# A change to a kernel

A Trainium2 kernel in raw Bass. Each change is traced through the code before it is run; then its result is given, and at the end why.

## The inputs

From the reference program:

~~~python
D_MODEL = 1024
BATCH = 1
SEQ = 256
DEPTH = 1
MEM_LEN = 256
EPS = 1e-5
GLA_HEADS = 4
GLA_WIDTH_V = D_MODEL // 2
GLA_DV = GLA_WIDTH_V // GLA_HEADS
GLA_DK = GLA_DV // 2
GLA_WIDTH_K = GLA_HEADS * GLA_DK
GLA_GATE_RANK = 16
GLA_TAU = 16.0
GLA_CHUNK = 64
SGU_WIDTH = D_MODEL // 2
SGU_GROUPS = 4
SGU_GROUP_DIM = SGU_WIDTH // SGU_GROUPS
SGU_CHUNK = 128
N_BRANCH = 2
OFF_Q = 0
OFF_K = OFF_Q + GLA_WIDTH_K
OFF_V = OFF_K + GLA_WIDTH_K
OFF_R = OFF_V + GLA_WIDTH_V
OFF_A = OFF_R + GLA_WIDTH_V
OFF_U = OFF_A + GLA_GATE_RANK
OFF_SV = OFF_U + SGU_WIDTH
OFF_G = OFF_SV + SGU_WIDTH
IN_COLS = OFF_G + N_BRANCH * D_MODEL
XATTN_HEADS = 4
XATTN_DH = D_MODEL // XATTN_HEADS
N_EXPERTS = 32
TOP_K = 4
D_FF_EXPERT = D_MODEL
SWIGLU_ALPHA = 1.702
SWIGLU_LIMIT = 7.0
MOE_BLOCK = 128
kernel_name = 'hybrid_gla_sgu_xattn_moe_layer'
_drawn_inputs = setup_inputs
def setup_inputs(seed: int = 0) -> dict:
    key = jax.random.key(seed)
    keys = iter(jax.random.split(key, 40))
    f32 = jnp.float32
    def nrm(shape, scale):
        return jax.random.normal(next(keys), shape, f32) * scale
    L = DEPTH
    return {
        'x': nrm((BATCH, SEQ, D_MODEL), 1.0),
        'mem': nrm((BATCH, MEM_LEN, D_MODEL), 1.0),
        'norm_mix_g': 1.0 + nrm((L, D_MODEL), 0.02),
        'w_in': nrm((L, D_MODEL, IN_COLS), D_MODEL ** -0.5),
        'gla_w_a2': nrm((L, GLA_GATE_RANK, GLA_WIDTH_K), GLA_GATE_RANK ** -0.5),
        'gla_b_a': nrm((L, GLA_WIDTH_K), 0.1),
        'gla_out_g': 1.0 + nrm((L, GLA_WIDTH_V), 0.02),
        'sgu_norm_g': 1.0 + nrm((L, SGU_WIDTH), 0.02),
        'sgu_norm_b': nrm((L, SGU_WIDTH), 0.02),
        'sgu_w': nrm((L, SGU_GROUPS, SGU_CHUNK, SGU_CHUNK), SGU_CHUNK ** -0.5),
        'sgu_b': 1.0 + nrm((L, SGU_GROUPS, SGU_CHUNK), 0.1),
        'w_proj_a': nrm((L, GLA_WIDTH_V, D_MODEL), GLA_WIDTH_V ** -0.5),
        'w_proj_b': nrm((L, SGU_WIDTH, D_MODEL), SGU_WIDTH ** -0.5),
        'w_mix_out': nrm((L, D_MODEL, D_MODEL), D_MODEL ** -0.5),
        'norm_x_g': 1.0 + nrm((L, D_MODEL), 0.02),
        'norm_mem_g': 1.0 + nrm((L, D_MODEL), 0.02),
        'w_xq': nrm((L, D_MODEL, D_MODEL), D_MODEL ** -0.5),
        'w_xk': nrm((L, D_MODEL, D_MODEL), D_MODEL ** -0.5),
        'w_xv': nrm((L, D_MODEL, D_MODEL), D_MODEL ** -0.5),
        'w_xo': nrm((L, D_MODEL, D_MODEL), D_MODEL ** -0.5),
        'norm_ffn_g': 1.0 + nrm((L, D_MODEL), 0.02),
        'w_router': nrm((L, D_MODEL, N_EXPERTS), D_MODEL ** -0.5),
        'b_router': nrm((L, N_EXPERTS), 0.01),
        'w_e1': nrm((L, N_EXPERTS, D_MODEL, 2 * D_FF_EXPERT), D_MODEL ** -0.5),
        'b_e1': nrm((L, N_EXPERTS, 2 * D_FF_EXPERT), 0.01),
        'w_e2': nrm((L, N_EXPERTS, D_FF_EXPERT, D_MODEL), D_FF_EXPERT ** -0.5),
        'b_e2': nrm((L, N_EXPERTS, D_MODEL), 0.01),
        'norm_final_g': 1.0 + nrm((D_MODEL,), 0.02),
    }
def setup_inputs(seed=0):
    import zlib
    import numpy as np
    out = dict(_drawn_inputs(seed))
    spreads = {}
    factors = {'sgu_norm_g': 2.738,
     'sgu_norm_b': 3.291,
     'norm_x_g': 5.209,
     'norm_mem_g': 3.605,
     'b_e1': 32.356,
     'b_e2': 37.381,
     'norm_final_g': 9.697,
     'norm_ffn_g': 4.334,
     'b_router': 8.0}
    for name, (base, spread) in spreads.items():
        noise = np.random.default_rng([zlib.crc32(name.encode()), seed]).standard_normal(out[name].shape)
        drawn = base * np.exp(spread * noise) if base else spread * noise
        out[name] = jnp.asarray(drawn.astype(out[name].dtype))
    for name, factor in factors.items():
        out[name] = (out[name] * factor).astype(out[name].dtype)
    return out
~~~

## The kernel

This version passes the check below. Parts that the changes do not touch are left out, as marked.

~~~python
from contextlib import ExitStack
import concourse.bass as bass
from concourse import mybir
P = 128
F32 = mybir.dt.float32
F32R = mybir.dt.float32r
I32 = mybir.dt.int32
U32 = mybir.dt.uint32
ALU = mybir.AluOpType
ACT = mybir.ActivationFunctionType
AX = mybir.AxisListType.X
EPS = 1e-5
T = 256
TT = T // P
D = 1024
DC = D // P
HALF = 512
# ... lines 18 to 20 left out
SGU_G = 4
XH, XDH = 4, 256
N_EXP, TOPK, LIMIT, ALPHA = 32, 4, 7.0, 1.702
SLOTS = 64
ROUNDS = T // SLOTS
VEXP = ROUNDS * N_EXP
# ... lines 27 to 36 left out
UNROLL = 4
GROUPS_OF_EXPERTS = N_EXP // UNROLL
# ... lines 39 to 50 left out
GROUPS = (["vecs"] + each("xT") + ["aL", "q", "k", "la", "v0", "v1", "r0", "r1", "sv0", "sv1", "wsT", "u0", "u1",
                                   "att0", "att1", "koT"] + each("memT")
          + ["ga00", "ga10", "kv0", "kv1", "kv2", "mix0", "mix1", "ga01", "ga11", "o0", "o1",
             "gb00", "gb10", "gb01", "gb11", "oT0", "oT1", "sboT0", "sboT1"]
          + each("ya") + each("yb") + ["kT0", "kT1"] + each("mT") + ["kT2", "kT3"]
# ... lines 56 to 62 stand in the diff
INDEX = {g: n for n, g in enumerate(GROUPS)}
N_BANKS = 8
def bank_of(group):
    return INDEX[group] % N_BANKS
BASE = bank_of("gT")
PUT_BANK, Y_BANK, GATHER_BANK = BASE, (BASE + 1) % N_BANKS, (BASE + 5) % N_BANKS
HIDDEN_BANKS = [(BASE + 6) % N_BANKS, (BASE + 7) % N_BANKS]
GATHER_BANK_USES = sum(n % N_BANKS == GATHER_BANK for n in range(INDEX["gT"]))
# ... lines 71 to 73 left out
def layer_program(nc, a, out):
    with ExitStack() as ctx:
        def sb(name, shape, dt=F32):
            return ctx.enter_context(nc.sbuf_tensor(name, shape, dt))
        def sem(name):
            return ctx.enter_context(nc.semaphore(name))
        ps = ctx.enter_context(nc.psum_tensor("ps", [P, N_BANKS, HALF], F32))
        raw = sb("raw", [P, N_RAW_SLOTS * PIECE_HALF])
        with ExitStack() as early:
            def early_sb(name, shape):
                return early.enter_context(nc.sbuf_tensor(name, shape, F32R))
            pairs = early_sb("pairs", [P, N_PAIR_SLOTS, 2, DC // 2, HALF])
            hT = early_sb("hT", [P, 2, DC, T])
            memT = early_sb("memT", [P, 2, DC, T])
        late = sb("late", [P, 2 * N_PAIR_SLOTS * PIECE_HALF + 4 * DC * T])
        with ExitStack() as early:
            def early_sb(name, shape, dt=F32):
                return early.enter_context(nc.sbuf_tensor(name, shape, dt))
            wa_parts = early_sb("wa_parts", [P, 2, DC, RANK], F32R)
            wa = early_sb("wa", [P, DC, RANK])
            wa2 = early_sb("wa2", [RANK, 2 * P])
# ... lines 95 to 101 stand in the diff
        same_half = sb("same_half", [P, P])
        rows = sb("rows", [P, TT, D])
        normed = sb("normed", [P, TT, D])
# ... lines 105 to 108 left out
        upper_r = ctx.enter_context(nc.sbuf_tensor("upper_r", [P, P], F32R))
        ones_r = ctx.enter_context(nc.sbuf_tensor("ones_r", [P, P], F32R))
        mask = ctx.enter_context(nc.sbuf_tensor("mask", [P, TT, N_EXP], F32R))
# ... lines 112 to 122 stand in the diff
        def carve(cols, p=P):
            v = shared[0:p, at[0]:at[0] + cols]
# ... lines 125 to 162 left out
        g_ffn = sgu_vectors[:, 0:D]
        b1_rows = shared[:, 8 * 1024:9 * 1024]
        side_rows = side.rearrange("p a b -> p (a b)")
        side_T = side.rearrange("p a b -> p (a b)").rearrange("p (c t) -> p c t", c=DC)
        at[0] = CHUNK
        table = cut(carve(TT * 160), TT, 160)
        gates = cut(carve(TT * VEXP), TT, VEXP)
        eq = carve(TT * TOPK * N_EXP).rearrange("p (t k e) -> p t k e", t=TT, k=TOPK)
        lg = cut(carve(TT * N_EXP), TT, N_EXP)
        gateT = carve(T, N_EXP)
        take = cut(carve(TT * SLOTS), TT, SLOTS)
# ... lines 174 to 186 left out
        trips = sb("trips", [1, 1], I32)
        top_i = sb("top_i", [P, TT, 8], U32)
        bank_filled = [sem(f"bank_filled{b}") for b in range(N_BANKS)]
        bank_emptied = [sem(f"bank_emptied{b}") for b in range(N_BANKS)]
# ... lines 191 to 193 left out
        names = """high_made low_made first_half_used wa_split high_by_scalar high_by_vector x_in0 x_in1 mem_in
            small_in wa_in wa2_in wsgu_in gsgu_in wr_in gffn_in gfin_in b1_in b2_in out_sent ident_made
            consts_made zeros_made eps_made x1_ss x2_ss f_ss wsgu_masked x_sq x_std x_rstd x_normed mem_sq
# ... lines 197 to 207 stand in the diff
            k = n % N_RAW_SLOTS
            return raw[:, k * PIECE_HALF:(k + 1) * PIECE_HALF]
# ... lines 210 to 213 left out
        def split_used(eng, m):
            if m % 2 == 0:
                eng.wait_ge(s["first_half_used"], m // 2 + 1)
# ... lines 217 to 240 left out
        def bank(group):
            return ps[:, bank_of(group), :]
        def filled(eng, group):
            eng.wait_ge(bank_filled[bank_of(group)], use_of(group))
        def emptied(eng, group):
            eng.wait_ge(bank_emptied[bank_of(group)], use_of(group))
# ... lines 247 to 356 left out
        def _(pool):
# ... lines 358 to 360 left out
            g.affine_select(out=ident[:], in_=ident[:], compare_op=ALU.not_equal, fill=1.0, base=0,
                            pattern=[[-1, P]], channel_multiplier=1).then_inc(s["ident_made"], 1)
# ... lines 363 to 374 left out
            g.memset(scan_keep[:].rearrange("p (n c) -> p n c", c=GLA_C)[:, :, 0:1], 0.0)
            g.affine_select(out=upper[:], in_=ones[:], compare_op=ALU.is_ge, fill=0.0, base=-1,
# ... lines 377 to 383 stand in the diff
            pool.wait_ge(s["consts_made"], 2)
            g.memset(keep_att[0:64, 64:128], 0.0).then_inc(s["consts_made"], 1)
            g.tensor_copy(ones_r[:], ones[:])
            g.tensor_copy(upper_r[:], upper[:]).then_inc(s["consts_made"], 1)
# ... lines 388 to 394 left out
            g.affine_select(out=w_sgu, in_=w_sgu, compare_op=ALU.is_ge, fill=0.0, base=0,
                            pattern=[[0, SGU_G], [-1, P]], channel_multiplier=1).then_inc(s["wsgu_masked"], 1)
            for m in range(2, HALVES):
                low_part(m)
# ... lines 399 to 405 stand in the diff
            A.preload_act_table(ACT.Sqrt)
            def squares(src, scratch, col, done):
                for t in range(TT):
                    A.activation(scratch[:, t, :], src[:, t, :], ACT.Square,
                                 accum_out=stat[:, col + t:col + t + 1]).then_inc(s[done], 1)
            def root(dst, src, width, ready, need, done):
                sc.wait_ge(s[ready], need)
                A.activation(dst, src, ACT.Sqrt, scale=1.0 / width, bias=eps).then_inc(s[done], 1)
            def half_squares(name, col, t, n, scratch):
                c = slice(n * HALF, (n + 1) * HALF)
                A.activation(scratch[:, t, c], rows[:, t, c], ACT.Square,
                             accum_out=stat[:, col + 2 * t + n:col + 2 * t + n + 1]).then_inc(s[name + "_sq"], 1)
# ... lines 418 to 422 left out
            split = [0]
# ... lines 424 to 434 left out
            def plain_T(prefix, t, k, dst):
                copy_out(f"{prefix}{t}{k}", dst[:, 4 * k:4 * k + 4, t * P:(t + 1) * P])
# ... lines 437 to 528 left out
            def norm_half(name, col, t, n, scratch=normed):
                emptied(sc, f"{name}{t}{n}")
                half_squares(name, col, t, n, scratch)
                if n == 1:
                    root(stat[:, col + 4 + t:col + 5 + t], stat[:, col + 4 + t:col + 5 + t], D, name + "_ss", t + 1,
                         name + "_std")
# ... lines 535 to 555 left out
            def soft(h):
                sc.wait_ge(s["s_neg"], h + 1)
                for t in range(TT):
                    A.activation(probs[:, h, t, :], bank(f"sc{h}")[:, t * T:(t + 1) * T], ACT.Exp, scale=XDH ** -0.5,
                                 bias=stat[:, 40 + 2 * h + t:41 + 2 * h + t],
# ... lines 561 to 566 left out
            high_parts("xo1", 0)
            soft(2)
            soft(3)
# ... lines 570 to 581 stand in the diff
                             bias=stat[:, 60 + t:61 + t], accum_out=stat[:, 88 + t:89 + t]).then_inc(s["gate_exp"], 1)
            def copy_gathered(need):
                sc.wait_ge(s["gather_filled"], need)
                by_part = gathered.rearrange("s (b i p) -> s b p i", b=W1_CHUNKS // 2, i=W1_SUB)
                in_rows = ps[:, GATHER_BANK, :].rearrange("s (b p i) -> s b p i", b=W1_CHUNKS // 2, i=W1_SUB)
                A.activation(by_part, in_rows, ACT.Copy).then_inc(s["gather_copied"], 1)
            def copy_gathered_T(need):
                sc.wait_ge(s["xeT_filled"], need)
                A.activation(xeT, ps[:, GATHER_BANK, :].rearrange("p (a b) -> p a b", a=4), ACT.Copy).then_inc(
                    s["xeT_made"], 1)
# ... lines 592 to 599 stand in the diff
                sc.wait_ge(s["putT_filled"], v + 1)
                A.activation(putT, ps[:, PUT_BANK, 0:TT * P].rearrange("p (a b) -> p a b", a=TT), ACT.Copy).then_inc(
                    s["putT_made"], 1)
                copy_gathered(v + 2)
                sc.wait_ge(s["actT_filled"], v + 1)
                A.activation(actT, ps[:, PUT_BANK, :].rearrange("p (a b) -> p a b", a=4), ACT.Copy).then_inc(
                    s["actT_made"], 1)
# ... lines 607 to 613 stand in the diff
            A.preload_act_table(ACT.Sqrt)
            for k in range(4):
                sc.wait_ge(s[f"y_added{k}"], n * UNROLL)
                half_squares("f", N_OUT, k // 2, k % 2, normed)
                if k % 2:
                    col = N_OUT + 4 + k // 2
                    root(stat[:, col:col + 1], stat[:, col:col + 1], D, "f_ss", k // 2 + 1, "f_std")
        @block.vector
        def _(ve):
            V = nc.vector
            def inv(col, n, std, done, need=1):
                ve.wait_ge(s[std], need)
                V.reciprocal(stat[:, col:col + n], stat[:, col:col + n]).then_inc(s[done], 1)
            def norm_tile(name, col, t, dst, done, squared, gain=None):
                ve.wait_ge(s[name + "_sq"], squared)
                ss = stat[:, col + 4 + t:col + 5 + t]
                V.tensor_tensor(ss, stat[:, col + 2 * t:col + 2 * t + 1], stat[:, col + 2 * t + 1:col + 2 * t + 2],
                                ALU.add).then_inc(s[name + "_ss"], 1)
                inv(col + 4 + t, 1, name + "_std", name + "_rstd", t + 1)
                ve.wait_ge(s[name + "_rstd"], t + 1)
                for n in range(2):
                    c = slice(n * HALF, (n + 1) * HALF)
                    if gain is None:
                        ins = V.tensor_scalar(dst[:, t, c], rows[:, t, c], ss, None, ALU.mult)
                    else:
                        ins = V.scalar_tensor_tensor(dst[:, t, c], rows[:, t, c], ss, gain[:, c], ALU.mult, ALU.mult)
                    ins.then_inc(s[done], 1)
# ... lines 641 to 651 left out
            def plain_T(prefix, t, k, dst):
                copy_out(f"{prefix}{t}{k}", dst[:, 4 * k:4 * k + 4, t * P:(t + 1) * P])
# ... lines 654 to 657 left out
            def scaled_T(prefix, t, k, dst, gain):
# ... lines 659 to 673 left out
                last.then_inc(bank_emptied[bank_of(group)], 1)
            ve.wait_ge(s["x_in1"], 16)
            V.tensor_tensor_reduce(normed[:, 1, :], rows[:, 1, :], rows[:, 1, :], 1.0, 0.0, ALU.mult, ALU.add,
                                   stat[:, N_X + 5:N_X + 6]).then_inc(s["x_sq"], 1)
# ... lines 678 to 684 stand in the diff
                    scaled_T("xT", t, k, hT, G_MIX)
            filled(ve, "aL")
            V.tensor_copy(aT[:], bank("aL")[0:RANK, 0:T]).then_inc(bank_emptied[bank_of("aL")], 1)
            filled(ve, "la")
            V.tensor_scalar(z[:, 0, :], bank("la")[:, 0:T], vecs[:, B_A:B_A + 1], None, ALU.add)
            V.tensor_scalar(z[:, 1, :], bank("la")[:, T:2 * T], vecs[:, B_A + 1:B_A + 2], None,
                            ALU.add).then_inc(bank_emptied[bank_of("la")], 1)
# ... lines 692 to 806 left out
            for g in TN:
# ... lines 808 to 815 left out
                V.tensor_tensor(normed[:, t, c], normed[:, t, c], side[:, t, c], ALU.add).then_inc(s["mixed"], 1)
# ... lines 817 to 820 left out
            for q in range(4):
                e = slice(N_EXP * q, N_EXP * (q + 1))
                V.tensor_copy(pick[e, :].rearrange("p (r e) -> p r e", r=ROUNDS),
                              ident[e, e].unsqueeze(1).to_broadcast([N_EXP, ROUNDS, N_EXP]))
            for q in range(2):
                h = slice(64 * q, 64 * q + 64)
# ... lines 827 to 832 stand in the diff
            for q in (1, 3):
                e = slice(N_EXP * q, N_EXP * (q + 1))
                last = V.tensor_tensor(b1_parts[e, :], b1_rows[e, :], b1_parts[e, :], ALU.subtract)
            last.then_inc(s["b1_split"], 1)
            def add_rows(name, t, n):
                group, c = f"{name}{t}{n}", slice(n * HALF, (n + 1) * HALF)
                filled(ve, group)
                V.tensor_tensor(rows[:, t, c], bank(group), rows[:, t, c], ALU.add).then_inc(
                    bank_emptied[bank_of(group)], 1)
# ... lines 842 to 856 left out
            def normalise(h):
# ... lines 858 to 860 left out
                V.tensor_tensor(probs[:, h], probs[:, h],
                                stat[:, 32 + 2 * h:34 + 2 * h].unsqueeze(2).to_broadcast([P, TT, T]),
                                ALU.mult).then_inc(bank_emptied[bank_of(f"sc{h}")], 1)
# ... lines 864 to 867 left out
            for h in range(0, XH, 2):
# ... lines 869 to 871 left out
                normalise(h + 1)
                probs_turned(h)
# ... lines 874 to 893 stand in the diff
                ve.wait_ge(s["top_made"], t + 1)
# ... lines 895 to 929 stand in the diff
            ve.wait_ge(s["cnt_sum"], 1)
            V.tensor_scalar(stat[0:1, 105:106], stat[0:1, 104:105], 1.0, float(GROUPS_OF_EXPERTS), ALU.add,
# ... lines 932 to 959 stand in the diff
            def add_scattered(experts):
                for t in range(TT):
                    for j in range(2):
                        k = 2 * t + j
                        c = slice(j * HALF, (j + 1) * HALF)
                        ve.wait_ge(s[f"scatter_filled{k}"], experts)
# ... lines 966 to 973 stand in the diff
                    last = V.tensor_scalar(put[:, t], slot_iota[:].unsqueeze(1).to_broadcast([P, 2, SLOTS]),
# ... lines 975 to 981 stand in the diff
                V.tensor_scalar(lin, ps[:, HIDDEN_BANKS[1], :], LIMIT, -LIMIT, ALU.min, ALU.max).then_inc(s["lin_made"], 1)
                ve.wait_ge(s["lin_made"], v + 1)
                V.scalar_tensor_tensor(lin, lin, 1.0, glu, ALU.add, ALU.mult).then_inc(s["lin_glu"], 1)
                ve.wait_ge(s["lin_glu"], v + 1)
                ve.wait_ge(s["sig_made"], v + 1)
# ... lines 987 to 992 stand in the diff
            add_scattered(n * UNROLL)
# ... lines 994 to 997 left out
        def _(pe):
            M = nc.tensor
            def start_group(group):
                if INDEX[group] >= N_BANKS:
                    pe.wait_ge(bank_emptied[bank_of(group)], use_of(group) - 1)
            def end_group(ins, group):
                ins.then_inc(bank_filled[bank_of(group)], 1)
            def transposes(group, blocks):
                start_group(group)
                for n, (src, rows_) in enumerate(blocks):
                    w = src.shape[0]
                    last = M.transpose(bank(group)[0:rows_, n * w:(n + 1) * w], src, ident[0:w, 0:w])
                end_group(last, group)
            def rows_T(prefix, t, k, src, ready, need):
                pe.wait_ge(s[ready], need)
                transposes(f"{prefix}{t}{k}", [(src[:, t, c * P:(c + 1) * P], P) for c in range(4 * k, 4 * k + 4)])
            PART_PRODUCTS = [(0, 0), (0, 1), (1, 0)]
            def has_half(name, half):
                pe.wait_ge(s["low_made"], 2 * PIECES.index(name) + half + 1)
            def rows_half(group, lhs, name, half, t):
                if half == 0:
                    start_group(group)
                w = pair(2 * PIECES.index(name) + half)
                for a, b in PART_PRODUCTS:
                    for c in range(DC // 2):
                        first, final = half == 0 and a + b + c == 0, half == 1 and a == 1 and c == DC // 2 - 1
                        last = M.matmul(bank(group), lhs[:, a, half * (DC // 2) + c, t * P:(t + 1) * P], w[:, b, c, :],
                                        start=first, stop=final, skip_group_check=True)
                if half == 1:
                    end_group(last, group)
                return last
# ... lines 1029 to 1037 left out
            def row_products_in_turn(prefix, suffix, lhs, name):
                for t in range(TT):
                    for half in range(2):
                        if t == 0:
                            has_half(name, half)
                        last = rows_half(f"{prefix}{t}{suffix}", lhs, name, half, t)
                        if half == 0 and t == TT - 1:
                            last.then_inc(s["first_half_used"], 1)
            def features_half(groups, name, half, rhs, made=None):
# ... lines 1047 to 1051 left out
                for n, group in enumerate(groups):
                    if half == 0:
                        start_group(group)
                    for i in range(2):
                        f = 2 * n + i
                        for b, a in PART_PRODUCTS:
                            for c in range(DC // 2):
                                first = half == 0 and i + a + b + c == 0
                                final = half == 1 and i == 1 and b == 1 and c == DC // 2 - 1
                                last = M.matmul(bank(group)[:, i * T:(i + 1) * T], w[:, b, c, f * P:(f + 1) * P],
                                                rhs[:, a, half * (DC // 2) + c, :], start=first, stop=final,
                                                skip_group_check=True)
                    if half == 1:
                        end_group(last, group)
                if half == 0:
                    last.then_inc(s["first_half_used"], 1)
# ... lines 1068 to 1074 stand in the diff
                rows_T("xT", t, k, normed, "x_normed", 2 * t + k + 1)
            pe.wait_ge(s["wa_split"], 2)
# ... lines 1077 to 1227 left out
            attend(1)
            probs_T(2)
# ... lines 1230 to 1283 stand in the diff
                         start=True, stop=False, skip_group_check=True)
            def chunk_arrived(i, c, step_is_first):
                if not step_is_first:
# ... lines 1287 to 1294 left out
            def scatter(experts, with_bias=()):
# ... lines 1296 to 1298 left out
                for t in range(TT):
                    for j in range(2):
                        q, k = slice(64 * j, 64 * j + 64), 2 * t + j
                        M.matmul(ps[:, SCATTER_BANKS[k], :], putT[q, t, :], y_rows[q, :], start=k not in with_bias,
                                 stop=True, skip_group_check=True).then_inc(s[f"scatter_filled{k}"], 1)
            def expert(i, k, step_is_first=False):
                v = i * UNROLL + k
                pe.wait_ge(s["pick_e_made"], v + 1)
# ... lines 1307 to 1312 stand in the diff
                    j0 = c // 2 * SLOTS
                    for part in range(W1_SUB):
                        w = w1_part(k * CHUNKS + c, part, step_is_first)
# ... lines 1316 to 1321 left out
                    last.then_inc(s["chunk_used"], 1)
                    if c == 0 and not step_is_first:
                        scatter(v)
# ... lines 1325 to 1332 stand in the diff
                last.then_inc(s["putT_filled"], 1)
                gather(v + 2)
# ... lines 1335 to 1341 left out
                for c in range(W2_CHUNKS):
                    c2 = k * CHUNKS + W1_CHUNKS + c
                    chunk_arrived(i, c2, step_is_first)
                    for part in range(W2_SUB):
                        w = w2_part(c2, part, step_is_first)
                        for j in range(2):
                            last = M.matmul(ps[64 * j:64 * j + 64, Y_BANK, :], actT[:, part, c * SLOTS:(c + 1) * SLOTS],
                                            w[:, j * HALF:(j + 1) * HALF], start=c + part == 0,
# ... lines 1350 to 1357 stand in the diff
            scatter(loop_count * UNROLL)
INPUTS = ["x", "mem", "norm_mix_g", "w_in", "gla_w_a2", "gla_b_a", "gla_out_g", "sgu_norm_g", "sgu_norm_b", "sgu_w",
# ... lines 1360 to 1372 left out
~~~

## The check

Each version is built for the chip and then run in the instruction-level simulator with its race detector on. The run must end, and the outputs must be finite and agree with the reference within bounds. A version can fail by a data race, a semaphore race, a deadlock, NaN or inf, wrong values, a read of memory that it has not written, or a refusal by the build. The simulator fills memory that was never written with NaN and refuses most reads of bytes that still belong to an earlier tile. The race detector takes semaphore waits and drains, with what follows from them, as order. Queue order serves between TensorE's matmuls and transposes, except in the row-tile case below; on another engine it does not order a compute instruction's write after an earlier compute instruction's read, whatever the distance. It also counts as data races, when nothing orders them, two engines on one PSUM bank and 32-partition quadrant, reads included; two matmuls from different row tiles of one tiling mode into one bank and quadrant; and two Pool instructions in which different Q7 cores both read or both write the same 16 partitions, the cores being counted from each operand's start partition. A wait on an engine's compute instruction covers its earlier compute instructions. Most reads of SBUF or PSUM bytes last written under another tensor's name are refused, padding included.

## Change 1, to the kernel above

~~~diff
--- before.py
+++ after.py
@@ -56,7 +56,7 @@
           + ["x100", "x110", "x101", "x111", "hT00", "hT01", "vm00", "vm10", "hT10", "hT11", "vm01", "vm11"]
           + ["xq0", "xq1", "xq2", "xq3", "sc0", "sc1", "pT0", "pT1", "sc2", "sc3", "ao0", "ao1", "pT2", "pT3",
              "ao2", "ao3"]
-          + ["x200", "x210", "x201", "x211", "hf00", "hf01", "lg0", "hf10", "hf11", "lg1", "pos", "gT"])
+          + ["x200", "x210", "x201", "hf00", "hf10", "x211", "hf01", "lg0", "lg1", "pos0", "pos1", "hf11", "gT"])
 HIGH_BY_SCALAR = ["xT01", "xT11", "memT01", "memT11", "oT0", "oT1", "sboT0", "sboT1", "mT00", "mT01", "mT10", "mT11", "hT01", "hT11",
                   "ao0", "ao1", "ao2", "ao3"]
 HIGH_BY_VECTOR = ["xT00", "xT10", "memT00", "memT10", "hT00", "hT10"]
@@ -95,7 +95,7 @@
             aT = early_sb("aT", [RANK, T])
             scan_keep = early_sb("scan_keep", [P, T])
             keep_att = early_sb("keep_att", [P, P])
-            vec_rows = early_sb("vec_rows", [30, P])
+            vec_rows = early_sb("vec_rows", [38, P])
         b1_parts = ctx.enter_context(nc.sbuf_tensor("b1_parts", [P, D], F32R))
         pick_e = ctx.enter_context(nc.sbuf_tensor("pick_e", [P, P], F32R))
         pick = sb("pick", [P, VEXP])
@@ -112,11 +112,11 @@
         ones = sb("ones", [P, P])
         slot_iota = sb("slot_iota", [P, SLOTS])
         exp_iota = sb("exp_iota", [P, N_EXP])
-        vecs = sb("vecs", [P, 30])
+        vecs = sb("vecs", [P, 38])
         wr = sb("wr", [P, DC, N_EXP])
         router_bias = sb("router_bias", [P, N_EXP])
         stat = sb("stat", [P, 192])
-        G_MIX, G_X, G_MEM, B_A, B_SGU = 0, 8, 16, 24, 26
+        G_MIX, G_X, G_MEM, B_A, B_SGU, G_FFN = 0, 8, 16, 24, 26, 30
         N_X, N_MEM, N_X1, N_X2, N_OUT, EPS_COL = 128, 136, 144, 152, 160, 191
         eps = stat[:, EPS_COL:EPS_COL + 1]
         at = [0]
@@ -197,11 +197,11 @@
             mem_std mem_rstd mem_normed z_abs z_exp z_ln logs_made cum_made cum_exp cum_neg_exp cum_diff
             rest_exp keys_made r_sig r_gate sv_stat sv_mv sv_std sv_rstd sv_g sv_normed o_sq o_ss o_std
             o_rstd o_made mixed x1_sq x1_std x1_rstd x1_normed s_max s_neg s_exp s_rec x2_sq x2_std x2_rstd
-            x2_normed top_made idx_made idxf_made top_neg gate_exp gate_rec gate_made eq_made mask_made
+            x2_normed top_made idx_made top_neg gate_exp gate_rec gate_made eq_made mask_made
             geq_made gate_table pos_masked table_made cnt_cmp cnt_sum cnt_mul trips_made pick_made take_made
             put_made pick_e_made gather_filled gather_copied xeT_filled xeT_made glu_made sig_made
             lin_made lin_glu act_made putT_filled putT_made actT_filled actT_made y_filled y_copied
-            scatter_filled0 scatter_filled1 scatter_filled2 scatter_filled3 y_added0 y_added1 y_added2 y_added3 chunk_used b1_high b1_split f_sq f_std f_rstd f_made""".split()
+            scatter_filled0 scatter_filled1 scatter_filled2 scatter_filled3 y_added0 y_added1 y_added2 y_added3 chunk_used b1_high b1_split f_sq f_std f_rstd f_made wr_scaled first_take0""".split()
         s = {n: sem(n) for n in names}
         block = ctx.enter_context(nc.Block())
         def raw_half(n):
@@ -377,7 +377,7 @@
                             pattern=[[1, P]], channel_multiplier=-1)
             g.affine_select(out=keep_att[:], in_=ones[:], compare_op=ALU.is_ge, fill=0.0, base=0,
                             pattern=[[1, P]], channel_multiplier=-1)
-            g.iota(slot_iota[:], pattern=[[1, SLOTS]], base=0, channel_multiplier=0,
+            g.iota(slot_iota[:], pattern=[[1, SLOTS]], base=1, channel_multiplier=0,
                    allow_small_or_imprecise_dtypes=True)
             g.iota(exp_iota[:], pattern=[[1, N_EXP]], base=0, channel_multiplier=0,
                    allow_small_or_imprecise_dtypes=True).then_inc(s["consts_made"], 1)
@@ -399,7 +399,8 @@
         @block.scalar
         def _(sc):
             A = nc.scalar
-            small = [("norm_mix_g", G_MIX, 8), ("norm_x_g", G_X, 8), ("norm_mem_g", G_MEM, 8), ("gla_b_a", B_A, 2)]
+            small = [("norm_mix_g", G_MIX, 8), ("norm_x_g", G_X, 8), ("norm_mem_g", G_MEM, 8), ("gla_b_a", B_A, 2),
+                     ("norm_ffn_g", G_FFN, 8)]
             for name, r, n in small:
                 sc.dma_start(vec_rows[r:r + n, :], a[name][0].rearrange("(c p) -> c p", p=P)).then_inc(s["small_in"], 16)
             sc.dma_start(vec_rows[B_SGU:B_SGU + 4, :], a["sgu_b"][0]).then_inc(s["small_in"], 16)
@@ -570,12 +571,23 @@
             for h in range(XH):
                 high_of(f"ao{h}", hT[:, 0, 2 * h:2 * h + 2, :])
             high_parts("xo1", 1)
-            norm_half("x2", N_X2, 0, 0)
-            norm_half("x2", N_X2, 1, 0)
-            norm_half("x2", N_X2, 0, 1)
-            norm_half("x2", N_X2, 1, 1)
+            A.preload_act_table(ACT.Sqrt)
+            def x2_squares(t, n):
+                emptied(sc, f"x2{t}{n}")
+                half_squares("x2", N_X2, t, n, normed)
+            def x2_root(t):
+                sc.wait_ge(s["x2_sq"], 3 + t)
+                sc.wait_ge(s["x2_ss"], 2)
+                A.activation(stat[:, N_X2 + 6 + t:N_X2 + 7 + t], stat[:, N_X2 + 2 * t + 1:N_X2 + 2 * t + 2], ACT.Sqrt,
+                             scale=1.0 / D, bias=stat[:, N_X2 + 4 + t:N_X2 + 5 + t]).then_inc(s["x2_std"], 1)
+            x2_squares(0, 0)
+            x2_squares(1, 0)
+            plain_T("hf", 1, 0, side_T)
+            x2_squares(0, 1)
+            x2_root(0)
             plain_T("hf", 0, 1, side_T)
-            plain_T("hf", 1, 1, side_T)
+            x2_squares(1, 1)
+            x2_root(1)
             for t in range(TT):
                 sc.wait_ge(s["top_neg"], t + 1)
                 A.activation(stat[:, 80 + 4 * t:84 + 4 * t], stat[:, 64 + 8 * t:68 + 8 * t], ACT.Exp,
@@ -592,8 +604,6 @@
             A.preload_act_table(ACT.Sigmoid)
             copy_gathered(1)
             copy_gathered_T(1)
-            sc.wait_ge(s["trips_made"], 1)
-            n = sc.value_load(trips[0:1, 0:1], min_val=GROUPS_OF_EXPERTS, max_val=ROUNDS * GROUPS_OF_EXPERTS)
             def expert(v):
                 sc.wait_ge(s["glu_made"], v + 1)
                 A.activation(sig, glu, ACT.Sigmoid, scale=ALPHA).then_inc(s["sig_made"], 1)
@@ -607,7 +617,11 @@
                 copy_gathered_T(v + 2)
                 sc.wait_ge(s["y_filled"], v + 1)
                 A.activation(y_rows, ps[:, Y_BANK, :], ACT.Copy).then_inc(s["y_copied"], 1)
-            with sc.Fori(0, n) as i:
+            for k in range(UNROLL):
+                expert(k)
+            sc.wait_ge(s["trips_made"], 1)
+            n = sc.value_load(trips[0:1, 0:1], min_val=GROUPS_OF_EXPERTS, max_val=ROUNDS * GROUPS_OF_EXPERTS)
+            with sc.Fori(1, n) as i:
                 A.preload_act_table(ACT.Sigmoid)
                 for k in range(UNROLL):
                     expert(i * UNROLL + k)
@@ -678,7 +692,7 @@
             inv(N_X + 4, 2, "x_std", "x_rstd")
             scale_rows(normed, rows, N_X + 4, "x_rstd", "x_normed")
             filled(ve, "vecs")
-            V.tensor_copy(vecs[:], bank("vecs")[:, 0:30]).then_inc(bank_emptied[bank_of("vecs")], 1)
+            V.tensor_copy(vecs[:], bank("vecs")[:, 0:38]).then_inc(bank_emptied[bank_of("vecs")], 1)
             emptied(ve, "vecs")
             for k in range(2):
                 for t in range(TT):
@@ -827,6 +841,9 @@
                 V.memset(same_half[h, h], 1.0)
                 last = V.memset(same_half[h, 64 - 64 * q:128 - 64 * q], 0.0)
             last.then_inc(s["pick_made"], 1)
+            ve.wait_ge(s["wr_in"], 32)
+            V.tensor_tensor(wr[:], wr[:], vecs[:, G_FFN:G_FFN + DC].unsqueeze(2).to_broadcast([P, DC, N_EXP]),
+                            ALU.mult).then_inc(s["wr_scaled"], 1)
             ve.wait_ge(s["b1_in"], 64)
             V.tensor_copy(b1_parts[:], b1_rows).then_inc(s["b1_high"], 1)
             ve.wait_ge(s["b1_high"], 1)
@@ -874,20 +891,31 @@
                 probs_turned(h + 1)
             for h in range(XH):
                 low_of(f"ao{h}", hT[:, 1, 2 * h:2 * h + 2, :], hT[:, 0, 2 * h:2 * h + 2, :])
+            ve.wait_ge(s["pick_made"], 1)
+            V.tensor_scalar(pick_e[:], same_half[:], pick[:, 0:1], None, ALU.mult).then_inc(s["pick_e_made"], 1)
             add_rows("x2", 0, 0)
             add_rows("x2", 1, 0)
+            ve.wait_ge(s["x2_sq"], 2)
+            for t in range(TT):
+                V.tensor_scalar(stat[:, N_X2 + 4 + t:N_X2 + 5 + t], stat[:, N_X2 + 2 * t:N_X2 + 2 * t + 1], 1.0 / D, EPS,
+                                ALU.mult, ALU.add).then_inc(s["x2_ss"], 1)
+            plain_T("hf", 0, 0, side_T)
             add_rows("x2", 0, 1)
+            def x2_rstd(t):
+                return stat[:, N_X2 + 6 + t:N_X2 + 7 + t]
+            def norm_x2(t):
+                inv(N_X2 + 6 + t, 1, "x2_std", "x2_rstd", t + 1)
+                ve.wait_ge(s["x2_rstd"], t + 1)
+                for n in range(2):
+                    c = slice(n * HALF, (n + 1) * HALF)
+                    V.scalar_tensor_tensor(normed[:, t, c], rows[:, t, c], x2_rstd(t), g_ffn[:, c], ALU.mult,
+                                           ALU.mult).then_inc(s["x2_normed"], 1)
             ve.wait_ge(s["gffn_in"], 16)
-            norm_tile("x2", N_X2, 0, normed, "x2_normed", 3, g_ffn)
-            add_rows("x2", 1, 1)
-            plain_T("hf", 0, 0, side_T)
-            norm_tile("x2", N_X2, 1, normed, "x2_normed", 4, g_ffn)
-            ve.wait_ge(s["wr_in"], 32)
-            idx = stat[:, 0:8].rearrange("p (t k) -> p t k", t=TT)
+            norm_x2(0)
             def route(t):
                 filled(ve, f"lg{t}")
-                V.tensor_tensor(lg[:, t], bank(f"lg{t}")[:, 0:N_EXP], router_bias[:], ALU.add).then_inc(
-                    bank_emptied[bank_of(f"lg{t}")], 1)
+                V.scalar_tensor_tensor(lg[:, t], bank(f"lg{t}")[:, 0:N_EXP], x2_rstd(t), router_bias[:], ALU.mult,
+                                       ALU.add).then_inc(bank_emptied[bank_of(f"lg{t}")], 1)
                 emptied(ve, f"lg{t}")
                 top = stat[:, 64 + 8 * t:72 + 8 * t]
                 V.max(top, lg[:, t, :]).then_inc(s["top_made"], 1)
@@ -895,35 +923,61 @@
                 V.max_index(top_i[:, t, :], top, lg[:, t, :]).then_inc(s["idx_made"], 1)
                 V.tensor_scalar(stat[:, 60 + t:61 + t], top[:, 0:1], -1.0, None, ALU.mult).then_inc(s["top_neg"], 1)
                 ve.wait_ge(s["idx_made"], t + 1)
-                V.tensor_copy(idx[:, t, :], top_i[:, t, 0:TOPK]).then_inc(s["idxf_made"], 1)
-                ve.wait_ge(s["idxf_made"], t + 1)
-                V.tensor_tensor(eq[:, t], idx[:, t, :].unsqueeze(2).to_broadcast([P, TOPK, N_EXP]),
+                V.tensor_tensor(eq[:, t], top_i[:, t, 0:TOPK].unsqueeze(2).to_broadcast([P, TOPK, N_EXP]),
                                 exp_iota[:].unsqueeze(1).to_broadcast([P, TOPK, N_EXP]), ALU.is_equal).then_inc(
                     s["eq_made"], 1)
                 ve.wait_ge(s["eq_made"], t + 1)
                 with nc.allow_low_precision(reason="the sums are 0 and 1"):
                     V.tensor_reduce(mask[:, t], eq[:, t].rearrange("p k e -> p e k"), AX, ALU.add).then_inc(
                         s["mask_made"], 1)
-            plain_T("hf", 1, 0, side_T)
+            def place(t):
+                filled(ve, f"pos{t}")
+                V.scalar_tensor_tensor(table[:, t, 0:N_EXP], bank(f"pos{t}")[:, 0:N_EXP], 1.0, mask[:, t, :], ALU.add,
+                                       ALU.mult).then_inc(s["pos_masked"], 1)
+                ve.wait_ge(s["pos_masked"], t + 1)
+                V.tensor_scalar(take[:, t, :], slot_iota[:], table[:, t, 0:1], None, ALU.is_equal).then_inc(
+                    s["first_take0"] if t == 0 else s["take_made"], 1)
+            V.memset(table[:, :, VEXP:160], 0.0)
             route(0)
+            add_rows("x2", 1, 1)
+            place(0)
+            plain_T("hf", 1, 1, side_T)
+            norm_x2(1)
             route(1)
-            filled(ve, "pos")
-            V.scalar_tensor_tensor(lg, bank("pos")[:, 0:TT * N_EXP].rearrange("p (t e) -> p t e", t=TT), 1.0, mask[:],
-                                   ALU.add, ALU.mult).then_inc(s["pos_masked"], 1)
-            V.tensor_reduce(stat[:, 92:93], bank("pos")[:, TT * N_EXP:3 * N_EXP], AX, ALU.max).then_inc(
-                bank_emptied[bank_of("pos")], 1)
-            ve.wait_ge(s["pos_masked"], 1)
-            for r in range(ROUNDS):
-                V.tensor_scalar(table[:, :, r * N_EXP:(r + 1) * N_EXP], lg, float(-1 - SLOTS * r), None, ALU.add)
-            V.memset(table[:, :, VEXP:160], -1.0).then_inc(s["table_made"], 1)
+            place(1)
+            V.tensor_reduce(stat[:, 92:93], bank("pos1")[:, N_EXP:2 * N_EXP], AX, ALU.max).then_inc(
+                bank_emptied[bank_of("pos1")], 1)
+            for r in range(1, ROUNDS):
+                last = V.tensor_scalar(table[:, :, r * N_EXP:(r + 1) * N_EXP], table[:, :, 0:N_EXP], float(-SLOTS * r),
+                                       None, ALU.add)
+            last.then_inc(s["table_made"], 1)
             def make_take(v):
                 for t in range(TT):
                     last = V.tensor_scalar(take[:, t, :], slot_iota[:], table[:, t, bass.ds(v, 1)], None, ALU.is_equal)
                 last.then_inc(s["take_made"], 1)
+            gate4 = stat[:, 80:88].rearrange("p (t k) -> p t k", t=TT)
+            for t in range(TT):
+                ve.wait_ge(s["gate_exp"], t + 1)
+                V.reciprocal(stat[:, 90 + t:91 + t], stat[:, 88 + t:89 + t]).then_inc(s["gate_rec"], 1)
+            for t in range(TT):
+                ve.wait_ge(s["gate_rec"], t + 1)
+                V.tensor_scalar(gate4[:, t, :], gate4[:, t, :], stat[:, 90 + t:91 + t], None,
+                                ALU.mult).then_inc(s["gate_made"], 1)
+            for t in range(TT):
+                ve.wait_ge(s["gate_made"], t + 1)
+                V.tensor_tensor(eq[:, t], eq[:, t], gate4[:, t, :].unsqueeze(2).to_broadcast([P, TOPK, N_EXP]),
+                                ALU.mult).then_inc(s["geq_made"], 1)
+            ve.wait_ge(s["geq_made"], 2)
+            V.tensor_reduce(gates[:, :, 0:N_EXP], eq.rearrange("p t k e -> p t e k"), AX, ALU.add).then_inc(
+                s["gate_table"], 1)
+            ve.wait_ge(s["gate_table"], 1)
+            for r in range(1, ROUNDS):
+                last = V.tensor_copy(gates[:, :, r * N_EXP:(r + 1) * N_EXP], gates[:, :, 0:N_EXP])
+            last.then_inc(s["gate_table"], 1)
+            ve.wait_ge(s["gate_table"], 2)
             ve.wait_ge(s["table_made"], 1)
-            make_take(0)
-            emptied(ve, "pos")
-            V.tensor_scalar(stat[0:1, 100:100 + ROUNDS - 1], slot_iota[0:1, 1:ROUNDS], float(SLOTS), stat[0:1, 92:93],
+            emptied(ve, "pos1")
+            V.tensor_scalar(stat[0:1, 100:100 + ROUNDS - 1], slot_iota[0:1, 0:ROUNDS - 1], float(SLOTS), stat[0:1, 92:93],
                             ALU.mult, ALU.is_lt).then_inc(s["cnt_cmp"], 1)
             ve.wait_ge(s["cnt_cmp"], 1)
             V.tensor_reduce(stat[0:1, 104:105], stat[0:1, 100:100 + ROUNDS - 1], AX, ALU.add).then_inc(s["cnt_sum"], 1)
@@ -932,28 +986,6 @@
                             ALU.mult).then_inc(s["cnt_mul"], 1)
             ve.wait_ge(s["cnt_mul"], 1)
             V.tensor_copy(trips[0:1, 0:1], stat[0:1, 105:106]).then_inc(s["trips_made"], 1)
-            gate4 = stat[:, 80:88].rearrange("p (t k) -> p t k", t=TT)
-            for t in range(TT):
-                ve.wait_ge(s["gate_exp"], t + 1)
-                V.reciprocal(stat[:, 90 + t:91 + t], stat[:, 88 + t:89 + t]).then_inc(s["gate_rec"], 1)
-            for t in range(TT):
-                ve.wait_ge(s["gate_rec"], t + 1)
-                V.tensor_scalar(gate4[:, t, :], gate4[:, t, :], stat[:, 90 + t:91 + t], None,
-                                ALU.mult).then_inc(s["gate_made"], 1)
-            for t in range(TT):
-                ve.wait_ge(s["gate_made"], t + 1)
-                V.tensor_tensor(eq[:, t], eq[:, t], gate4[:, t, :].unsqueeze(2).to_broadcast([P, TOPK, N_EXP]),
-                                ALU.mult).then_inc(s["geq_made"], 1)
-            ve.wait_ge(s["geq_made"], 2)
-            for r in range(ROUNDS):
-                V.tensor_reduce(gates[:, :, r * N_EXP:(r + 1) * N_EXP], eq.rearrange("p t k e -> p t e k"), AX,
-                                ALU.add).then_inc(s["gate_table"], 1)
-            filled(ve, "gT")
-            V.tensor_copy(gateT, bank("gT")[0:N_EXP, 0:T]).then_inc(bank_emptied[bank_of("gT")], 1)
-            ve.wait_ge(s["gate_table"], ROUNDS)
-            ve.wait_ge(s["pick_made"], 1)
-            ve.wait_ge(s["trips_made"], 1)
-            n = ve.value_load(trips[0:1, 0:1], min_val=GROUPS_OF_EXPERTS, max_val=ROUNDS * GROUPS_OF_EXPERTS)
             act_by_part = act.rearrange("s (i p) -> s p i", i=W2_SUB)
             def in_rows(v):
                 return v.rearrange("s (p i) -> s p i", i=W2_SUB)
@@ -966,8 +998,9 @@
                         V.tensor_tensor(rows[:, t, c], ps[:, SCATTER_BANKS[k], :], rows[:, t, c], ALU.add).then_inc(
                             s[f"y_added{k}"], 1)
             def expert(v, is_first=False):
-                V.tensor_scalar(pick_e[:], same_half[:], pick[:, bass.ds(v, 1)], None, ALU.mult).then_inc(
-                    s["pick_e_made"], 1)
+                if not is_first:
+                    V.tensor_scalar(pick_e[:], same_half[:], pick[:, bass.ds(v, 1)], None, ALU.mult).then_inc(
+                        s["pick_e_made"], 1)
                 ve.wait_ge(s["gather_filled"], v + 1)
                 make_take(v + 1)
                 for t in range(TT):
@@ -975,7 +1008,10 @@
                                            table[:, t, bass.ds(v, 1)], gates[:, t, bass.ds(v, 1)],
                                            ALU.is_equal, ALU.mult)
                 last.then_inc(s["put_made"], 1)
-                if not is_first:
+                if is_first:
+                    filled(ve, "gT")
+                    V.tensor_copy(gateT, bank("gT")[0:N_EXP, 0:T]).then_inc(bank_emptied[bank_of("gT")], 1)
+                else:
                     add_scattered(v)
                 ve.wait_ge(s["chunk_used"], v * (CHUNKS - 1) + W1_CHUNKS)
                 V.tensor_scalar(glu, ps[:, HIDDEN_BANKS[0], :], LIMIT, None, ALU.min).then_inc(s["glu_made"], 1)
@@ -987,6 +1023,8 @@
                 V.tensor_tensor(act_by_part, in_rows(lin), in_rows(sig), ALU.mult).then_inc(s["act_made"], 1)
             for k in range(UNROLL):
                 expert(k, k == 0)
+            ve.wait_ge(s["trips_made"], 1)
+            n = ve.value_load(trips[0:1, 0:1], min_val=GROUPS_OF_EXPERTS, max_val=ROUNDS * GROUPS_OF_EXPERTS)
             with ve.Fori(1, n) as i:
                 for k in range(UNROLL):
                     expert(i * UNROLL + k)
@@ -1068,7 +1106,7 @@
             def turned(prefix):
                 return lambda half, t: emptied(pe, f"{prefix}{t}{half}")
             pe.wait_ge(s["ident_made"], 2)
-            pe.wait_ge(s["small_in"], 16 * 5)
+            pe.wait_ge(s["small_in"], 16 * 6)
             transposes("vecs", [(vec_rows[:], P)])
             for g in TN:
                 t, k = int(g[0]), int(g[1])
@@ -1230,54 +1268,72 @@
             probs_T(3)
             attend(2)
             attend(3)
-            def logits(t):
-                start_group(f"lg{t}")
-                for c in range(DC):
-                    if c % 4 == 0:
-                        emptied(pe, f"hf{t}{c // 4}")
+            def logits(t, n):
+                if n == 0:
+                    pe.wait_ge(s["wr_scaled"], 1)
+                    start_group(f"lg{t}")
+                emptied(pe, f"hf{t}{n}")
+                for c in range(4 * n, 4 * n + 4):
                     last = M.matmul(bank(f"lg{t}")[:, 0:N_EXP], side_T[:, c, t * P:(t + 1) * P], wr[:, c, :],
                                     start=c == 0, stop=c == DC - 1)
-                end_group(last, f"lg{t}")
+                if n == 1:
+                    end_group(last, f"lg{t}")
+            def raw_rows_T(t, n):
+                emptied(pe, f"x2{t}{n}")
+                transposes(f"hf{t}{n}", [(rows[:, t, c * P:(c + 1) * P], P) for c in range(4 * n, 4 * n + 4)])
             def heads_made(half, t):
                 emptied(pe, f"ao{2 * half}")
                 emptied(pe, f"ao{2 * half + 1}")
             row_products("x2", "0", hT, "xo0", heads_made)
-            row_products_in_turn("x2", "1", hT, "xo1")
-            rows_T("hf", 0, 0, normed, "x2_normed", 1)
-            rows_T("hf", 0, 1, normed, "x2_normed", 2)
-            pe.wait_ge(s["wr_in"], 32)
-            logits(0)
-            rows_T("hf", 1, 0, normed, "x2_normed", 3)
-            rows_T("hf", 1, 1, normed, "x2_normed", 4)
-            logits(1)
+            has_half("xo1", 0)
+            rows_half("x201", hT, "xo1", 0, 0)
+            raw_rows_T(0, 0)
+            has_half("xo1", 1)
+            rows_half("x201", hT, "xo1", 1, 0)
+            raw_rows_T(1, 0)
+            rows_half("x211", hT, "xo1", 0, 1).then_inc(s["first_half_used"], 1)
+            raw_rows_T(0, 1)
+            logits(0, 0)
+            logits(1, 0)
+            logits(0, 1)
+            rows_half("x211", hT, "xo1", 1, 1)
+            def count(group, col, l, t, start, stop):
+                return M.matmul(bank(group)[:, col * N_EXP:(col + 1) * N_EXP], l[:], mask[:, t, :], start=start, stop=stop,
+                                skip_group_check=True)
             pe.wait_ge(s["consts_made"], 4)
-            start_group("pos")
-            pos = [(0, upper_r, 0), (1, ones_r, 0), (2, ones_r, 0), (1, upper_r, 1), (2, ones_r, 1)]
-            for n, (o, l, t) in enumerate(pos):
-                pe.wait_ge(s["mask_made"], t + 1)
-                last = M.matmul(bank("pos")[:, o * N_EXP:(o + 1) * N_EXP], l[:], mask[:, t, :], start=n == 0,
-                                stop=n == len(pos) - 1, skip_group_check=True)
-            end_group(last, "pos")
+            pe.wait_ge(s["mask_made"], 1)
+            start_group("pos0")
+            end_group(count("pos0", 0, upper_r, 0, True, True), "pos0")
+            start_group("pos1")
+            count("pos1", 0, ones_r, 0, True, False)
+            count("pos1", 1, ones_r, 0, False, False)
+            raw_rows_T(1, 1)
+            def gather_rows(t):
+                for j in range(2):
+                    last = M.matmul(ps[64 * j:64 * j + 64, GATHER_BANK, :], take[:, t, :],
+                                    normed[:, t, j * HALF:(j + 1) * HALF], start=t == 0, stop=t == 1,
+                                    skip_group_check=True)
+                return last
+            pe.wait_ge(bank_emptied[GATHER_BANK], GATHER_BANK_USES)
+            pe.wait_ge(s["x2_normed"], 2)
+            pe.wait_ge(s["first_take0"], 1)
+            gather_rows(0)
+            logits(1, 1)
+            pe.wait_ge(s["mask_made"], 2)
+            count("pos1", 0, upper_r, 1, False, False)
+            end_group(count("pos1", 1, ones_r, 1, False, True), "pos1")
+            pe.wait_ge(s["x2_normed"], 4)
+            pe.wait_ge(s["take_made"], 1)
+            gather_rows(1).then_inc(s["gather_filled"], 1)
             def gather(need_take):
                 pe.wait_ge(s["take_made"], need_take)
-                for t in range(TT):
-                    for j in range(2):
-                        last = M.matmul(ps[64 * j:64 * j + 64, GATHER_BANK, :], take[:, t, :],
-                                        normed[:, t, j * HALF:(j + 1) * HALF], start=t == 0, stop=t == 1,
-                                        skip_group_check=True)
-                last.then_inc(s["gather_filled"], 1)
+                gather_rows(0)
+                gather_rows(1).then_inc(s["gather_filled"], 1)
             def gather_T(need_copy):
                 pe.wait_ge(s["gather_copied"], need_copy)
                 for q in range(4):
                     last = M.transpose(ps[:, GATHER_BANK, q * P:(q + 1) * P], gathered[:, q * P:(q + 1) * P], ident[:])
                 last.then_inc(s["xeT_filled"], 1)
-            pe.wait_ge(bank_emptied[GATHER_BANK], GATHER_BANK_USES)
-            gather(1)
-            pe.wait_ge(s["trips_made"], 1)
-            loop_count = pe.value_load(trips[0:1, 0:1], min_val=GROUPS_OF_EXPERTS, max_val=ROUNDS * GROUPS_OF_EXPERTS)
-            pe.wait_ge(s["gate_table"], ROUNDS)
-            transposes("gT", [(gates[:, t, 0:N_EXP], N_EXP) for t in range(TT)])
-            gather_T(1)
             def output_biases(k):
                 t, j = k // 2, k % 2
                 M.matmul(ps[:, SCATTER_BANKS[k], :], gateT[:, t * P:(t + 1) * P], b2[:, j * HALF:(j + 1) * HALF],
@@ -1307,6 +1363,8 @@
                 for h in range(2):
                     M.matmul(ps[:, HIDDEN_BANKS[h], :], pick_e[:], b1_parts[:, h * HALF:(h + 1) * HALF],
                              start=True, stop=False, skip_group_check=True)
+                if step_is_first and k == 0:
+                    gather_T(1)
                 pe.wait_ge(s["xeT_made"], v + 1)
                 for c in range(W1_CHUNKS):
                     chunk_arrived(i, k * CHUNKS + c, step_is_first)
@@ -1325,8 +1383,11 @@
                     elif c == 0 and k > 0:
                         scatter(k, (0, 3) if k == 1 else (k - 1,))
                     elif c == 0:
-                        emptied(pe, "gT")
-                        pe.wait_ge(s["b2_in"], 16)
+                        pe.wait_ge(s["gate_table"], 1)
+                        transposes("gT", [(gates[:, t, 0:N_EXP], N_EXP) for t in range(TT)])
+                if step_is_first and k == 0:
+                    emptied(pe, "gT")
+                    pe.wait_ge(s["b2_in"], 16)
                 pe.wait_ge(s["put_made"], v + 1)
                 for t in range(TT):
                     last = M.transpose(ps[:, PUT_BANK, t * P:(t + 1) * P], put[:, t].rearrange("p j s -> p (j s)"), ident[:])
@@ -1350,8 +1411,11 @@
                                             stop=c == W2_CHUNKS - 1 and part == W2_SUB - 1, skip_group_check=True)
                     last.then_inc(s["chunk_used"] if c < W2_CHUNKS - 1 else s["y_filled"], 1)
             pe.wait_ge(s["b1_split"], 1)
+            emptied(pe, "pos1")
             for k in range(UNROLL):
                 expert(0, k, True)
+            pe.wait_ge(s["trips_made"], 1)
+            loop_count = pe.value_load(trips[0:1, 0:1], min_val=GROUPS_OF_EXPERTS, max_val=ROUNDS * GROUPS_OF_EXPERTS)
             with pe.Fori(1, loop_count) as i:
                 for k in range(UNROLL):
                     expert(i, k)
~~~

### Trace

1. Hunks in order.
 - GROUPS tail: 12 names become 13 ("pos" splits into pos0, pos1), reordered. This moves banks and BASE.
 - vec_rows and vecs: 30 to 38 columns, with G_FFN = 30. small_in target goes from 80 to 96.
 - Names: idxf_made dropped; wr_scaled and first_take0 added.
 - slot_iota base goes from 0 to 1.
 - Scalar: new x2 squares and roots; the first four experts run ahead of the loop.
 - Vector: wr scaled by the gain, pick_e made early, x2 norm rebuilt, route/place, gates moved earlier, trips loaded later.
 - Tensor: raw-row transposes, logits in halves, split counts, gather in two halves, gT after the first chunk.

2. Banks. Let x200 sit at bank b. Then x210 is b+1, x201 b+2, hf00 b+3, hf10 b+4, x211 b+5, hf01 b+6, lg0 b+7, lg1 b, pos0 b+1, pos1 b+2, hf11 b+3, gT b+4.
 So BASE = b+4, PUT = b+4, Y = b+5, GATHER = b+1, and HIDDEN = b+2 and b+3. SCATTER_BANKS is not printed; the remaining banks are b, b+6, b+7 and one more. The old list had gT at b+3, and everything is relative to BASE.

3. Is GATHER_BANK free when gather_rows(0) starts? The wait is `pe.wait_ge(bank_emptied[GATHER_BANK], GATHER_BANK_USES)`. Bank b+1 was last used by pos0, so the count includes it. Who increments bank_emptied for pos0?
 `place(t)` reads `bank(f"pos{t}")[:, 0:N_EXP]` and does `.then_inc(s["pos_masked"], 1)`, with no bank_emptied increment. For pos1 the later `V.tensor_reduce(... bank("pos1")[:, N_EXP:2 * N_EXP] ...)` increments bank_of("pos1"). For pos0 no printed line does so.
 GATHER_BANK_USES is `sum(n % N_BANKS == GATHER_BANK for n in range(INDEX["gT"]))`. If pos0 lies in GATHER_BANK, the wait may never be met.

4. The position is checked by offset from gT. Counting back: hf11 −1, pos1 −2, pos0 −3, lg1 −4, lg0 −5, hf01 −6, x211 −7, hf10 −8. GATHER_BANK is BASE+5, congruent to BASE−3, which is pos0. So pos0 counts in GATHER_BANK_USES and needs one bank_emptied increment.
 In the old list, −3 was hf11 and −1 was pos, so that wait fell on hf11, emptied by plain_T.
 Could another increment reach bank b+1? After pos0 no group lands there: the next would be index gT+5, which does not exist. All earlier uses supply one increment each, which makes USES−1.

5. Could an earlier group on that bank supply two increments? `use_of(group)` is in left-out lines. Waits of the form `emptied(eng, group)` at use_of, and `start_group` at use_of − 1, imply one increment per use. The code passing before fits this. x210, the previous group in the bank, is incremented once by `add_rows`.
 Is the sem initialised otherwise, or does a use in lines 71 to 73 adjust the count? GATHER_BANK_USES is defined in the printed line just before those. Nothing printed changes it.

6. Does the diff hide an increment in `place`? The increments there are `pos_masked` and `first_take0`/`take_made`; the bank name appears only in `filled(ve, f"pos{t}")` and in the read of `bank(f"pos{t}")`. `first_take0` has its own wait on the tensor queue, and its producer follows pos_masked, so it would cover the read of pos0. The separate bank_emptied wait is still there, however.
 The count is therefore checked from the definition side. bank_emptied[b+1] receives one increment per group n with n mod 8 = b+1. The groups are those below INDEX["gT"], pos0 the last of them. The wait demands all.
 Unless some group in that residue class gets two increments, the tensor queue stops here. Candidates are the attention groups: sc{h} is released by `normalise`, with `.then_inc(bank_emptied[bank_of(f"sc{h}")], 1)`, once each. No double is visible.

7. Consequence. The tensor queue stops before gather_rows(0), so logits(1, 1) is never issued. The vector engine then waits in route(1) on `filled(ve, "lg1")`, and the scalar engine waits on top_neg at 2. No engine holds a further increment for bank b+1, so the stop is for ever.

8. Remaining places.
 - start_group for pos0 waits for use_of − 1, met by x210's add_rows. pos1's predecessor is x201, emptied by add_rows("x2", 0, 1). hf11's is hf00, copied by plain_T. lg1's is x200. hf01 and lg0 follow left-out groups (ao or pT).
 - x2_std: the root for t has bias ss0/D + EPS and input ss1, which gives sqrt((ss0+ss1)/D + EPS). Both x2_sq counts are right: issue order (0,0), (1,0), (0,1), (1,1) gives 3 and 4, and x2_ss needs 2.
 - x2_root(0) writes column N_X2+6, and reciprocal waits x2_std at 1. Columns 150 and 151 are below N_OUT's 160.
 - side_T holds raw rows, wr is scaled by the gain, and rstd multiplies in route. The logits agree with the earlier form.
 - slot_iota from 1 matches (pos+1)·mask, with 0 for unrouted rows. Round r subtracts 64r, so slots 1 to 64 match. trips compares 64·1..64·3 with the maximum, as before.
 - vecs: `[38, P]` transposes to 38 columns, and small_in gets four DMAs, one more for sgu_b, and one further: 6 against the old 5.

9. Race suspects. normed is the Square scratch and then norm_x2's destination. Does norm_x2(0) wait for squares (0,1)? inv waits x2_std ≥ 1, and x2_root(0) follows `wait_ge(x2_sq, 3)`, which closes it. For t = 1 the wait is x2_std ≥ 2, after x2_sq ≥ 4.
 make_take(1) overwrites take only after `gather_filled` ≥ 1, raised by gather_rows(1), which on the queue follows gather_rows(0).
 `eq[:, t]` takes a U32 top_i against an fp32 iota. VectorE converts integer inputs to fp32 by the Trainium skill's account of the engine, and indices below 32 stay exact.

10. Weighing. The one certain fault is the gather wait: pos0 now falls in GATHER_BANK (gT − 3), GATHER_BANK_USES counts it, and `place(0)` reads that bank without raising bank_emptied. On every schedule the wait lacks one increment. Nothing met earlier on the tensor queue looks broken. The left-out definition of use_of and unseen early groups leave a small doubt. The forecast is a deadlock at the first gather.

Verdict before the run: it deadlocks (chance of passing: 6 in 100).

### Result

The version deadlocked.

~~~text
DeadlockException: Deadlock detected!
simulate(): machine quiescent with 29 timeline(s) still parked — deadlock:
  core 0 I-1409: parked on SemWait { wait: SyncWait { sync_type: semaphore, id: 100, ant_name: Some("bank_filled0"), wait_mode: sem_ge_imm, wait_value: Some(13), wait_reg: None }, receive_overhead_ns: 7 }
  core 0 I-172: parked on SemWait { wait: SyncWait { sync_type: semaphore, id: 100, ant_name: Some("bank_filled0"), wait_mode: sem_ge_imm, wait_value: Some(13), wait_reg: None }, receive_overhead_ns: 0 }
  core 0 I-3528: parked on SemWait { wait: SyncWait { sync_type: semaphore, id: 109, ant_name: Some("bank_emptied1"), wait_mode: sem_ge_imm, wait_value: Some(13), wait_reg: None }, receive_overhead_ns: 12 }
[cut]
~~~

## Trying a fix

Steps 3 to 7 found it. `bank_emptied1` at 13 is the gather's wait, one short because `place(0)` never releases `pos0`; `bank_filled0` at 13 is the wait for `lg1`, on the vector engine and on the sync engine. The masking read must raise the bank's count, which keeps the guard.

~~~diff
--- before.py
+++ after.py
@@ -934,6 +934,9 @@
                 filled(ve, f"pos{t}")
                 V.scalar_tensor_tensor(table[:, t, 0:N_EXP], bank(f"pos{t}")[:, 0:N_EXP], 1.0, mask[:, t, :], ALU.add,
-                                       ALU.mult).then_inc(s["pos_masked"], 1)
-                ve.wait_ge(s["pos_masked"], t + 1)
+                                       ALU.mult).then_inc(bank_emptied[bank_of("pos0")] if t == 0 else s["pos_masked"], 1)
+                if t == 0:
+                    emptied(ve, "pos0")
+                else:
+                    ve.wait_ge(s["pos_masked"], 1)
                 V.tensor_scalar(take[:, t, :], slot_iota[:], table[:, t, 0:1], None, ALU.is_equal).then_inc(
                     s["first_take0"] if t == 0 else s["take_made"], 1)
~~~

The only read of `pos0` now supplies the missing increment, so the gather can start after that read. `place(0)` waits on the same count before using `table`; `pos_masked` then rises once, for `place(1)`, and its wait is 1. `pos1` keeps its single release. The later expert steps were never reached, so a hidden race or aliasing fault there is the main risk, but the printed waits look complete. Chance of passing: 84 in 100.

The patched version passed the check.

The run confirms that one missing release on `pos0` was the only thing failing the check: the expert steps, never reached before, now pass too. The patched version was not run on a chip. The patch cures the fault and gives up no overlap, because `place(0)` merely waits on another count for the same instruction. No other printed place needs mending: `pos1` is released by the `V.tensor_reduce` after its last read.

## Why change 1 failed

The deciding rule is the code's own count: each use of a bank owes one release, and `GATHER_BANK_USES` counts every use of the gather bank before gT.

The gather wait also stands in the passing kernel. There the group three before gT was hf11, released by `plain_T("hf", 1, 1, side_T)` on the scalar engine.

A chip would be harmed too: the Trainium skill's page on debugging hangs lists unsatisfiable semaphore waits as a cause (not run).

The trace in hindsight. Steps 3 and 4 decided it, and step 7's chain to lg1 agrees with the message.

Step 2 is false in "the remaining banks are b, b+6, b+7 and one more": b+1 to b+5 are taken, so exactly three remain.

Step 8 is false in "Columns 150 and 151": N_X2 is 152, so N_X2+6 and N_X2+7 are 158 and 159, still below 160. Also false there is "left-out groups (ao or pT)": hf01 follows ao2 and lg0 follows ao3, both printed.

Steps 5 and 10 left `use_of` and lines 71 to 73 open. The deadlock message settles it: the wait for `bank_emptied1` at 13 was never met, so no second release had made up the count. The pass of the patched version, which adds one release and no other increment to that bank, shows that only one was missing.

To carry over. When groups are reordered or one is split, and a later wait counts every use of a bank, find which group now falls in that bank and check that its last reader, a later compute instruction of that reader's engine, or an instruction that has waited for that reader, raises that bank's release, not only a semaphore of its own.
